# A change to a kernel

A Trainium2 kernel in Tile. Each change is traced through the code before it is run; then its result is given, and at the end why.

## The reference

~~~python
import math
import jax
import jax.numpy as jnp
from jax import lax
import numpy as np
D_MODEL = 1024
BATCH = 1
SEQ = 256
DEPTH = 4
CHUNK = 64
N_MIXERS = 3
N_A = (DEPTH + 2) // 3
N_B = (DEPTH + 1) // 3
N_C = DEPTH // 3
D_FF = 2816
EPS = 1e-6
NEG_INF = -1e30
HEADS_A = 16
HEAD_DIM_A = D_MODEL // HEADS_A
LEFT_CHUNKS = 8
BAND = (LEFT_CHUNKS + 1) * CHUNK
REL_CLIP = 128
GMLP_CHUNK = 128
D_GATE = D_MODEL
GMLP_GROUPS = 8
GMLP_GROUP_DIM = D_GATE // GMLP_GROUPS
HEADS_C = 8
HEAD_DIM_C = D_MODEL // (2 * HEADS_C)
Q_BLOCK = 128
kernel_name = 'hybrid_streaming_interleaved_block'
def rms_norm(x, g):
    xf = x.astype(jnp.float32)
    y = xf * lax.rsqrt(jnp.mean(xf * xf, axis=-1, keepdims=True) + EPS)
    return (y * g.astype(jnp.float32)).astype(x.dtype)
def swiglu(h, w_in, w_out):
    gate, up = jnp.split(h @ w_in, 2, axis=-1)
    return (jax.nn.silu(gate) * up) @ w_out
def mixer_a(h, w_qkv, rel_bias, w_o):
    B, S, D = h.shape
    nc = S // CHUNK
    pad = LEFT_CHUNKS * CHUNK
    q, k, v = jnp.split(h @ w_qkv, 3, axis=-1)
    q = q.reshape(B, nc, CHUNK, HEADS_A, HEAD_DIM_A).transpose(1, 0, 2, 3, 4)
    k = jnp.pad(k.reshape(B, S, HEADS_A, HEAD_DIM_A), ((0, 0), (pad, 0), (0, 0), (0, 0)))
    v = jnp.pad(v.reshape(B, S, HEADS_A, HEAD_DIM_A), ((0, 0), (pad, 0), (0, 0), (0, 0)))
    rel = jnp.clip(pad + jnp.arange(CHUNK)[:, None] - jnp.arange(BAND)[None, :], -REL_CLIP, REL_CLIP) + REL_CLIP
    bias = rel_bias.astype(jnp.float32)[:, rel]
    scale = HEAD_DIM_A ** -0.5
    def one_chunk(args):
        c, qc = args
        start = c * CHUNK
        kb = lax.dynamic_slice_in_dim(k, start, BAND, axis=1)
        vb = lax.dynamic_slice_in_dim(v, start, BAND, axis=1)
        s = jnp.einsum('bqhd,bkhd->bhqk', qc, kb).astype(jnp.float32) * scale + bias
        valid = (start - pad + jnp.arange(BAND)) >= 0
        s = jnp.where(valid, s, NEG_INF)
        p = jax.nn.softmax(s, axis=-1).astype(vb.dtype)
        return jnp.einsum('bhqk,bkhd->bqhd', p, vb)
    o = lax.map(one_chunk, (jnp.arange(nc), q))
    o = o.transpose(1, 0, 2, 3, 4).reshape(B, S, D)
    return o @ w_o
def mixer_b(h, w_in, ln_g, ln_b, w_s, b_s, w_o):
    B, S, _ = h.shape
    n = S // GMLP_CHUNK
    u, v = jnp.split(jax.nn.gelu(h @ w_in, approximate=False), 2, axis=-1)
    vf = v.astype(jnp.float32)
    mu = jnp.mean(vf, axis=-1, keepdims=True)
    var = jnp.mean(jnp.square(vf - mu), axis=-1, keepdims=True)
    v = ((vf - mu) * lax.rsqrt(var + EPS) * ln_g.astype(jnp.float32) + ln_b.astype(jnp.float32)).astype(h.dtype)
    v = v.reshape(B, n, GMLP_CHUNK, GMLP_GROUPS, GMLP_GROUP_DIM)
    causal = jnp.tril(jnp.ones((GMLP_CHUNK, GMLP_CHUNK), dtype=bool))
    w = jnp.where(causal[None], w_s, 0.0)
    sv = jnp.einsum('gts,bnsgc->bntgc', w, v) + b_s.T[None, None, :, :, None]
    y = u * sv.reshape(B, S, D_GATE)
    return y @ w_o
def mixer_c(h, w_qkv, lam, subln_g, w_o, lambda_init):
    B, S, D = h.shape
    nb = S // Q_BLOCK
    q, k, v = jnp.split(h @ w_qkv, 3, axis=-1)
    q = q.reshape(B, nb, Q_BLOCK, HEADS_C, 2, HEAD_DIM_C).transpose(1, 0, 2, 3, 4, 5)
    k = k.reshape(B, S, HEADS_C, 2, HEAD_DIM_C)
    v = v.reshape(B, S, HEADS_C, 2 * HEAD_DIM_C)
    lamf = lam.astype(jnp.float32)
    lam_full = jnp.exp(jnp.sum(lamf[0] * lamf[1])) - jnp.exp(jnp.sum(lamf[2] * lamf[3])) + lambda_init
    slopes = 2.0 ** (-8.0 * (jnp.arange(HEADS_C, dtype=jnp.float32) + 1.0) / HEADS_C)
    kpos = jnp.arange(S)
    scale = HEAD_DIM_C ** -0.5
    def one_block(args):
        blk, qblk = args
        qpos = blk * Q_BLOCK + jnp.arange(Q_BLOCK)
        dist = jnp.abs(qpos[:, None] - kpos[None, :]).astype(jnp.float32)
        alibi = -slopes[:, None, None] * dist
        allowed = kpos[None, :] < (qpos[:, None] // CHUNK + 1) * CHUNK
        s = jnp.einsum('bqhmd,bkhmd->bmhqk', qblk, k).astype(jnp.float32) * scale + alibi
        s = jnp.where(allowed, s, NEG_INF)
        p = jax.nn.softmax(s, axis=-1)
        a = p[:, 0] - lam_full * p[:, 1]
        return jnp.einsum('bhqk,bkhe->bqhe', a.astype(v.dtype), v)
    o = lax.map(one_block, (jnp.arange(nb), q))
    o = o.transpose(1, 0, 2, 3, 4).reshape(B, S, HEADS_C, 2 * HEAD_DIM_C)
    o = rms_norm(o, subln_g) * (1.0 - lambda_init)
    return o.reshape(B, S, D) @ w_o
def setup_inputs(seed: int = 0) -> dict:
    key = jax.random.key(seed)
    ks = jax.random.split(key, 20)
    def nrm(k, shape, scale):
        return jax.random.normal(k, shape, jnp.float32) * scale
    D = D_MODEL
    return {
        'x': nrm(ks[0], (BATCH, SEQ, D), 1.0),
        'norm_g': 1.0 + nrm(ks[1], (DEPTH, 6, D), 0.05),
        'ff1_w_in': nrm(ks[2], (DEPTH, D, 2 * D_FF), D ** -0.5),
        'ff1_w_out': nrm(ks[3], (DEPTH, D_FF, D), D_FF ** -0.5),
        'ff2_w_in': nrm(ks[4], (DEPTH, D, 2 * D_FF), D ** -0.5),
        'ff2_w_out': nrm(ks[5], (DEPTH, D_FF, D), D_FF ** -0.5),
        'a_w_qkv': nrm(ks[6], (N_A, D, 3 * D), D ** -0.5),
        'a_rel_bias': nrm(ks[7], (N_A, HEADS_A, 2 * REL_CLIP + 1), 0.5),
        'a_w_o': nrm(ks[8], (N_A, D, D), D ** -0.5),
        'b_w_in': nrm(ks[9], (N_B, D, 2 * D_GATE), D ** -0.5),
        'b_ln_g': 1.0 + nrm(ks[10], (N_B, D_GATE), 0.05),
        'b_ln_b': nrm(ks[11], (N_B, D_GATE), 0.05),
        'b_w_s': nrm(ks[12], (N_B, GMLP_GROUPS, GMLP_CHUNK, GMLP_CHUNK), GMLP_CHUNK ** -0.5),
        'b_b_s': 1.0 + nrm(ks[13], (N_B, GMLP_GROUPS, GMLP_CHUNK), 0.1),
        'b_w_o': nrm(ks[14], (N_B, D_GATE, D), D_GATE ** -0.5),
        'c_w_qkv': nrm(ks[15], (N_C, D, 3 * D), D ** -0.5),
        'c_lambda': nrm(ks[16], (N_C, 4, HEAD_DIM_C), 0.1),
        'c_subln_g': 1.0 + nrm(ks[17], (N_C, 2 * HEAD_DIM_C), 0.05),
        'c_w_o': nrm(ks[18], (N_C, D, D), D ** -0.5),
    }
def reference(x, norm_g, ff1_w_in, ff1_w_out, ff2_w_in, ff2_w_out, a_w_qkv, a_rel_bias, a_w_o, b_w_in, b_ln_g, b_ln_b, b_w_s, b_b_s, b_w_o, c_w_qkv, c_lambda, c_subln_g, c_w_o):
    for i in range(DEPTH):
        g = norm_g[i]
        x = x + 0.5 * rms_norm(swiglu(rms_norm(x, g[0]), ff1_w_in[i], ff1_w_out[i]), g[1])
        h = rms_norm(x, g[2])
        kind, j = i % N_MIXERS, i // N_MIXERS
        if kind == 0:
            m = mixer_a(h, a_w_qkv[j], a_rel_bias[j], a_w_o[j])
        elif kind == 1:
            m = mixer_b(h, b_w_in[j], b_ln_g[j], b_ln_b[j], b_w_s[j], b_b_s[j], b_w_o[j])
        else:
            lambda_init = 0.8 - 0.6 * math.exp(-0.3 * i)
            m = mixer_c(h, c_w_qkv[j], c_lambda[j], c_subln_g[j], c_w_o[j], lambda_init)
        x = x + rms_norm(m, g[3])
        x = x + 0.5 * rms_norm(swiglu(rms_norm(x, g[4]), ff2_w_in[i], ff2_w_out[i]), g[5])
    return x
_drawn_inputs = setup_inputs
def setup_inputs(seed=0):
    import zlib
    import numpy as np
    out = dict(_drawn_inputs(seed))
    spreads = {}
    factors = {'b_ln_g': 3.789, 'b_ln_b': 3.65}
    for name, (base, spread) in spreads.items():
        noise = np.random.default_rng([zlib.crc32(name.encode()), seed]).standard_normal(out[name].shape)
        drawn = base * np.exp(spread * noise) if base else spread * noise
        out[name] = jnp.asarray(drawn.astype(out[name].dtype))
    for name, factor in factors.items():
        out[name] = (out[name] * factor).astype(out[name].dtype)
    return out
~~~

## The kernel

This version passes the check below.

~~~python
import math
from contextlib import ExitStack
import concourse.bass as bass
import concourse.tile as tile
from concourse import mybir
from concourse._compat import with_exitstack
from concourse.masks import make_identity
F32 = mybir.dt.float32
BF16 = mybir.dt.bfloat16
F32R = mybir.dt.float32r
AF = mybir.ActivationFunctionType
ALU = mybir.AluOpType
AX = mybir.AxisListType
P = 128
D = 1024
S = 256
DEPTH = 4
KD = D // P
DFF = 2816
NJ = DFF // P
EPS = 1e-6
CHUNK = 64
HA = 16
HC = 8
LAMBDA_LAYER = 2
LAMBDA_INIT = 0.8 - 0.6 * math.exp(-0.3 * LAMBDA_LAYER)
WC = 2048
PIECE = 1024
SLOTS = 8
MASKED = -1e30
FAR = 1e32
@with_exitstack
def encoder_trunk_kernel(
    ctx: ExitStack,
    tc: tile.TileContext,
    x_t: bass.AP,
    gains: bass.AP,
    w: bass.AP,
    a_bias: bass.AP,
    b_ln_g: bass.AP,
    b_ln_b: bass.AP,
    b_ws: bass.AP,
    b_bs: bass.AP,
    c_lambda: bass.AP,
    c_subln: bass.AP,
    out: bass.AP,
):
    nc = tc.nc
    const = ctx.enter_context(tc.tile_pool(name="const", bufs=1))
    wpool = ctx.enter_context(tc.tile_pool(name="wpool", bufs=3))
    act = ctx.enter_context(tc.tile_pool(name="act", bufs=1))
    tmp = ctx.enter_context(tc.tile_pool(name="tmp", bufs=2))
    small = ctx.enter_context(tc.tile_pool(name="small", bufs=2))
    pp = ctx.enter_context(tc.tile_pool(name="pp", bufs=3, space=bass.MemoryType.PSUM))
    pst = ctx.enter_context(tc.tile_pool(name="pst", bufs=2, space=bass.MemoryType.PSUM))
    ctx.enter_context(
        tc.manual_schedule(engines={mybir.EngineType.PE, mybir.EngineType.DVE, mybir.EngineType.Activation})
    )
    class Stream:
        def __init__(self):
            self.pieces = {}
            self.raws = []
            self.now = 0
            self.split_next = 0
            self.allowed = SLOTS
            self.held = True
            self.pending = None
        def load(self):
            c = len(self.raws)
            raw = wpool.tile([P, WC], F32, tag="raw", name="w_raw")
            self.raws.append(raw)
            if c > 0:
                nc.sync.dma_start(raw, w[c])
        def split(self):
            i = self.split_next
            self.split_next += 1
            while len(self.raws) <= i // 2:
                self.load()
            raw = self.raws[i // 2][:, (i % 2) * PIECE:(i % 2 + 1) * PIECE]
            hi = wpool.tile([P, PIECE], F32R, tag="hi", name="w_hi", bufs=SLOTS)
            lo = wpool.tile([P, PIECE], F32R, tag="lo", name="w_lo", bufs=SLOTS)
            if i == 0:
                for a in range(0, PIECE, PIECE // 2):
                    self.high(raw, hi, slice(a, a + PIECE // 2))
                    self.low(raw, hi, lo, slice(a, a + PIECE // 2))
            else:
                self.high(raw, hi, slice(0, PIECE))
                self.settle()
                self.pending = (raw, hi, lo, slice(0, PIECE))
            if i % 2 == 1:
                self.raws[i // 2] = None
            self.pieces[i] = (hi, lo)
        def high(self, raw, hi, cols):
            nc.scalar.copy(hi[:, cols], raw[:, cols])
        def low(self, raw, hi, lo, cols):
            nc.vector.tensor_tensor(lo[:, cols], raw[:, cols], hi[:, cols].bitcast(F32), op=ALU.subtract)
        def settle(self):
            if self.pending:
                self.low(*self.pending)
                self.pending = None
        def pump(self, most=None):
            while not self.held and self.split_next < min(self.allowed, 2 * w.shape[0]) and most != 0:
                self.split()
                most = most and most - 1
        def peek(self, ahead=0):
            if self.now + ahead == self.split_next - 1:
                self.settle()
            return self.pieces[self.now + ahead]
        def done(self, n=1, most=None):
            for _ in range(n):
                del self.pieces[self.now]
                self.now += 1
                self.allowed += 1
            self.pump(most)
        def hold(self):
            self.held = True
        def resume(self):
            self.held = False
            self.pump()
    W = Stream()
    def mm3(o, ah, al, bh, bl, start, stop, skip=False):
        nc.tensor.matmul(o, ah, bh, start=start, stop=False, skip_group_check=skip)
        nc.tensor.matmul(o, al, bh, start=False, stop=False, skip_group_check=skip)
        nc.tensor.matmul(o, ah, bl, start=False, stop=stop, skip_group_check=skip)
    def pair():
        return pp.tile([P, 2, 512], F32, tag="pp", name="pp_t")
    def bank():
        return pst.tile([P, 512], F32, tag="pst", name="pst_t")
    xr = act.tile([P, KD, S], F32, tag="xr", name="xr")
    g_sb = const.tile([P, DEPTH, 6, KD], F32, name="g_sb")
    nc.scalar.dma_start(g_sb, gains)
    W.load()
    def load_x(a, b):
        nc.sync.dma_start(xr[:, a:b, :], x_t[:, a:b, :])
    def load_first(a, b):
        nc.sync.dma_start(W.raws[0][:, a:b], w[0][:, a:b])
    load_x(0, 2)
    load_first(0, PIECE // 2)
    load_first(PIECE // 2, PIECE)
    load_x(2, 5)
    load_x(5, KD)
    load_first(PIECE, WC)
    W.load()
    nc.scalar.preload_act_table(AF.Sqrt)
    ident = const.tile([P, P], F32, name="ident")
    make_identity(nc, ident)
    ones = const.tile([P, 2], F32, name="ones")
    nc.vector.memset(ones, 1.0)
    eps_t = const.tile([P, 1], F32, name="eps_t")
    nc.vector.memset(eps_t, EPS)
    filler = const.tile([P, S], BF16, name="filler")
    nc.vector.memset(filler, 1.0)
    for i in (1, 5):
        nc.vector.tensor_scalar_mul(g_sb[:, :, i, :], g_sb[:, :, i, :], 0.5)
    class Warm:
        def __init__(self):
            self.ps = pair()
        def __call__(self, n):
            for _ in range(n):
                nc.tensor.matmul(self.ps[:, 0, 0:S], filler[:, 0:P], filler, start=True, stop=True)
    def column_sums(ps, sq, first, last):
        for h in range(2):
            nc.tensor.matmul(
                ps[:, h:h + 1], sq[:, h * P:(h + 1) * P], ones[:, 0:1],
                start=(first and h == 0), stop=(last and h == 1), skip_group_check=True,
            )
    def inv_sqrt(srcs, n, scale):
        sd = small.tile([P, n], F32, tag=f"sd{n}", name="sd")
        for cols, src, bias in srcs:
            nc.scalar.activation(sd[:, cols], src, AF.Sqrt, bias=bias, scale=scale)
        r = small.tile([P, n], F32, tag=f"rs{n}", name="rs")
        nc.vector.reciprocal(r, sd)
        return r
    def spread(col, ps):
        nc.tensor.matmul(ps, col.broadcast_to([P, P]), ident, start=True, stop=True)
    def spread2(r):
        ps = bank()
        for h in range(2):
            spread(r[:, h:h + 1], ps[:, h * P:(h + 1) * P])
        return ps[:, 0:S]
    class Normed:
        def __init__(self, update, gain):
            self.h = act.tile([P, KD, S], F32R, tag="xh", name="xh")
            self.l = act.tile([P, KD, S], F32R, tag="xl", name="xl")
            acc = tmp.tile([P, 2, S], F32, tag="sqacc", name="sqacc", bufs=1)
            self.acc = acc
            groups = ((0, 1), (1, 2), (2, 4), (4, 6), (6, 8))
            update.multiply(*groups[0])
            for g, (a, b) in enumerate(groups):
                update.add(a, b)
                for k in range(a, b):
                    nc.scalar.activation(self.h[:, k, :], xr[:, k, :], AF.Copy, scale=gain[:, k:k + 1])
                if g > 1:
                    self.square(a - 2)
                if g > 0:
                    self.low(gain, *groups[g - 1])
                if g + 1 < len(groups):
                    update.multiply(*groups[g + 1])
            self.square(KD - 2)
            self.low(gain, *groups[-1])
            nc.vector.tensor_tensor(self.acc, self.acc, self.sq, op=ALU.add)
            nc.vector.tensor_tensor(self.acc[:, 0, :], self.acc[:, 0, :], self.acc[:, 1, :], op=ALU.add)
            W.resume()
        def square(self, a):
            if a == 0:
                nc.scalar.activation(self.acc, xr[:, 0:2, :], AF.Square)
                return
            if a > 2:
                nc.vector.tensor_tensor(self.acc, self.acc, self.sq, op=ALU.add)
            self.sq = tmp.tile([P, 2, S], F32, tag="sq2", name="sq2")
            nc.scalar.activation(self.sq, xr[:, a:a + 2, :], AF.Square)
        def low(self, gain, a, b):
            for k in range(a, b):
                nc.vector.scalar_tensor_tensor(
                    self.l[:, k, :], xr[:, k, :], gain[:, k:k + 1], self.h[:, k, :].bitcast(F32),
                    op0=ALU.mult, op1=ALU.subtract,
                )
        def sums(self, func, keep):
            ps = bank()
            column_sums(ps, self.acc[:, 0, :], True, True)
            if keep:
                self.bias = small.tile([P, 2], F32, tag="epsv", name="epsv", bufs=2)
                nc.vector.tensor_scalar(self.bias, ps[:, 0:2], EPS / D, EPS * EPS, op0=ALU.mult, op1=ALU.add)
            self.tok = inv_sqrt([(slice(0, 2), ps[:, 0:2], eps_t)], 2, 1.0 / D)
            nc.scalar.preload_act_table(func)
        def spread(self):
            ps = spread2(self.tok)
            self.bc = tmp.tile([P, S], F32, tag="rbc", name="rbc", bufs=1)
            nc.scalar.copy(self.bc, ps)
    class Branch:
        def __init__(self, gain):
            self.gain = gain
        def tile_done(self, d, ps):
            if d == 0:
                self.yg = act.tile([P, KD, S], F32, tag="yg", name="yg")
                self.acc = tmp.tile([P, S], F32, tag="ysq", name="ysq", bufs=1)
            sq = tmp.tile([P, S], F32, tag="sq1", name="sq1") if d > 0 else self.acc
            nc.scalar.activation(sq, ps, AF.Square)
            nc.scalar.activation(self.yg[:, d, :], ps, AF.Copy, scale=self.gain[:, d:d + 1])
            if d == KD - 1:
                self.ss = bank()
                column_sums(self.ss, self.acc, True, False)
                self.warm = Warm()
                self.warm(1)
                column_sums(self.ss, sq, False, True)
            elif d > 0:
                nc.vector.tensor_tensor(self.acc, self.acc, sq, op=ALU.add)
        def finish(self, pre=None):
            if pre is None:
                srcs = [(slice(0, 2), self.ss[:, 0:2], eps_t)]
            else:
                srcs = [(slice(h, h + 1), self.ss[:, h:h + 1], pre[:, h:h + 1]) for h in range(2)]
            f = inv_sqrt(srcs, 2, 1.0 / D)
            self.warm(8)
            fb = spread2(f)
            self.warm(12)
            return Update(self.yg, fb)
    class Update:
        def __init__(self, yg, fb):
            self.yg, self.fb, self.t = yg, fb, {}
        def multiply(self, a, b):
            t = tmp.tile([P, 2, S], F32, tag="upd", name="upd")[:, 0:b - a, :]
            nc.vector.tensor_tensor(
                t, self.yg[:, a:b, :], self.fb.unsqueeze(1).broadcast_to([P, b - a, S]), op=ALU.mult
            )
            self.t[a] = t
        def add(self, a, b):
            nc.vector.tensor_tensor(xr[:, a:b, :], xr[:, a:b, :], self.t.pop(a), op=ALU.add)
    LARGE = {"h0": 4 * D, "h1": 2 * D, "l0": 2 * D, "l1": 4 * D}
    def large(tag, shape, dtype=F32):
        t = act.tile([P, LARGE[tag]], dtype, tag=tag, name=tag)
        n = math.prod(shape)
        return t[:, 0:n].rearrange("p (a b) -> p a b", a=shape[0]) if len(shape) > 1 else t[:, 0:n]
    def blocks(piece):
        return [part.rearrange("p (k c) -> p k c", k=KD) for part in piece]
    def project_pair(n, together, between=lambda piece: None, finish=lambda ps: None):
        ps = pair()
        if together:
            ws = [blocks(W.peek(i)) for i in range(4)]
            for k in range(KD):
                for xs in (n.h, n.l):
                    for i in range(4):
                        o = ps[:, i // 2, i % 2 * S:(i % 2 + 1) * S]
                        for part in ws[i] if xs is n.h else ws[i][:1]:
                            nc.tensor.matmul(
                                o, part[:, k, :], xs[:, k, :], start=(k == 0 and i % 2 == 0 and xs is n.h and part is ws[i][0]),
                                stop=(k == KD - 1 and xs is n.l), skip_group_check=True,
                            )
            W.done(4, 2)
        else:
            for i in range(4):
                wh, wl = blocks(W.peek())
                for k in range(KD):
                    mm3(
                        ps[:, i // 2, i % 2 * S:(i % 2 + 1) * S], wh[:, k, :], wl[:, k, :], n.h[:, k, :], n.l[:, k, :],
                        start=(k == 0), stop=(k == KD - 1),
                    )
                between(i)
                if i == 3:
                    finish(ps)
                W.done(1, 2)
        return ps
    def ffn(l, which, update):
        n = Normed(update, g_sb[:, l, 4 * which, :])
        hs = [large(tag, (n, S), F32R) for tag, n in (("h0", 16), ("h1", 6), ("l0", 8), ("l1", 14))]
        def hidden(k, n=1):
            h, l = (hs[0], k) if k < 16 else (hs[1], k - 16), (hs[2], k) if k < 8 else (hs[3], k - 8)
            return [t[:, a:a + n, :] for t, a in (h, l)]
        first = l == 0 and which == 0
        def gate(jp, ps):
            gs = tmp.tile([P, 2, S], F32, tag="gs", name="gs")
            nc.vector.tensor_tensor(gs, ps[:, :, 0:S], n.bc.unsqueeze(1).broadcast_to([P, 2, S]), op=ALU.mult)
            nc.scalar.activation(gs, gs, AF.Silu)
            hf = tmp.tile([P, 2, S], F32, tag="hf", name="hf", bufs=3)
            nc.vector.tensor_tensor(hf, ps[:, :, S:2 * S], gs, op=ALU.mult)
            hh, hl = hidden(2 * jp, 2)
            nc.scalar.copy(hh, hf)
            nc.vector.tensor_tensor(hl, hf, hh.bitcast(F32), op=ALU.subtract)
        held = [None]
        def between(jp):
            def at(i):
                if jp == 1 and i == 0:
                    n.sums(AF.Silu, keep=True)
                if jp == 1 and i == 1:
                    n.spread()
                    gate(0, held[0])
            return at
        for jp in range(NJ // 2):
            ps = project_pair(n, jp == 0 and not first, between(jp))
            if jp == 0:
                held[0] = ps
            else:
                gate(jp, ps)
        nc.scalar.preload_act_table(AF.Sqrt)
        br = Branch(g_sb[:, l, 4 * which + 1, :])
        b = 0
        for d in range(KD):
            o = pair()[:, 0, 0:S]
            for k in range(NJ):
                wh, wl = blocks(W.peek())
                hh, hl = hidden(k)
                mm3(o, wh[:, b, :], wl[:, b, :], hh[:, 0, :], hl[:, 0, :], start=(k == 0), stop=(k == NJ - 1))
                b += 1
                if b == KD:
                    if d == KD - 1 and k == NJ - 1:
                        W.hold()
                    W.done()
                    b = 0
            br.tile_done(d, o)
        return br.finish(n.bias)
    def project_out(parts, gain, between=lambda k: None):
        br = Branch(gain)
        ws = [blocks(W.peek(e)) for e in range(4)]
        os = [ps[:, e, 0:S] for ps in (pair(), pair()) for e in range(2)]
        for k in range(KD):
            between(k)
            oh, ol = parts(k)
            for (wh, wl), o in zip(ws, os):
                nc.tensor.matmul(o, wh[:, k, :], oh, start=(k == 0), stop=False, skip_group_check=True)
                nc.tensor.matmul(o, wl[:, k, :], oh, start=False, stop=False, skip_group_check=True)
            for (wh, wl), o in zip(ws, os):
                nc.tensor.matmul(o, wh[:, k, :], ol, start=False, stop=(k == KD - 1), skip_group_check=True)
            if k >= 4:
                W.pump(1)
        W.done(4, 2)
        for d in range(4):
            br.tile_done(d, os[d])
        for d in range(4, KD):
            o = pair()[:, 0, 0:S]
            wh, wl = blocks(W.peek())
            for k in range(KD):
                oh, ol = parts(k)
                mm3(o, wh[:, k, :], wl[:, k, :], oh, ol, start=(k == 0), stop=(k == KD - 1))
            if d == KD - 1:
                W.hold()
            br.tile_done(d, o)
            W.done(1, 2 if d < KD - 2 else 0)
        return br.finish()
    def joined(early, outs):
        def parts(k, n=None):
            return [x[:, k % 4] if n is None else x[:, k % 4:k % 4 + n] for x in (early if k < 4 else outs)]
        return parts
    class Wide:
        def __init__(self, n, done):
            self.n, self.done = n, done
        def block(self, piece, kk):
            wh, wl = [part.rearrange("p (k c) -> p k c", k=2)[:, kk % 2, :] for part in piece]
            for xs, ws, first in ((self.n.h, wh, True), (self.n.h, wl, False), (self.n.l, wh, False)):
                for t in range(2):
                    nc.tensor.matmul(
                        self.ps[:, t, :], xs[:, kk, t * P:(t + 1) * P], ws,
                        start=(kk == 0 and first), stop=(kk == KD - 1 and xs is self.n.l), skip_group_check=True,
                    )
        def run(self, between=lambda q: None, most=2):
            self.ps = pair()
            for q in range(4):
                for kk in (2 * q, 2 * q + 1):
                    self.block(W.peek(), kk)
                if q == 3:
                    self.done()
                between(q)
                W.done(1, most)
    BLOCKS = ((0, 0), (1, 1), (1, 0))
    def scale_qk(n, ps):
        qk = tmp.tile([P, 4, S], F32, tag="qk", name="qk")
        nc.vector.tensor_tensor(
            qk, ps.rearrange("p e (u t) -> p (e u) t", u=2), n.bc.unsqueeze(1).broadcast_to([P, 4, S]), op=ALU.mult
        )
        return qk
    def scores(q, k):
        sc = pair()
        for n, (qt, kt) in enumerate(BLOCKS):
            for m in range(2):
                rows = slice(m * 64, (m + 1) * 64)
                nc.tensor.matmul(
                    sc[:, m, n * P:(n + 1) * P], q[rows, qt * P:(qt + 1) * P], k[rows, kt * P:(kt + 1) * P],
                    start=True, stop=True,
                )
        return sc
    def soft_exp(s, scale):
        nm = small.tile([P, 2, 2], F32, tag="nm", name="nm")
        nc.vector.tensor_reduce(nm[:, :, 0], s[:, :, 0:P], axis=AX.X, op=ALU.max, negate=True)
        nc.vector.tensor_reduce(nm[:, :, 1], s[:, :, P:3 * P], axis=AX.X, op=ALU.max, negate=True)
        if scale != 1.0:
            nc.vector.tensor_scalar_mul(nm, nm, scale)
        sums = small.tile([P, 2, 2], F32, tag="sums", name="sums")
        e = tmp.tile([P, 2, 3 * P], F32, tag="hf", name="ex", bufs=3)
        for m in range(2):
            for qt, cols in ((0, slice(0, P)), (1, slice(P, 3 * P))):
                nc.scalar.activation(
                    e[:, m, cols], s[:, m, cols], AF.Exp, bias=nm[:, m, qt:qt + 1], scale=scale,
                    accum_out=sums[:, m, qt:qt + 1],
                )
        return e, sums
    def inverse(sums):
        r = small.tile([P, 2, 2], F32, tag="rsum", name="rsum")
        nc.vector.reciprocal(r, sums)
        return r
    def transpose_probs(p, dst):
        ps = bank()
        for blk, at in ((0, 0), (2, 1), (1, 2)):
            nc.tensor.transpose(ps[:, at * P:(at + 1) * P], p[:, blk * P:(blk + 1) * P], ident)
        nc.scalar.copy(dst, ps[:, 0:3 * P])
    def attention(n, softmax, transposes, v_done, mix, prepare=lambda: None):
        wide = Wide(n, lambda: None)
        wide.run()
        ps_v = wide.ps
        qk, sc, pending, probs = {}, [], {}, {}
        def early(j):
            if j == 0:
                n.sums(AF.Exp, keep=False)
                v_done(0, ps_v)
            if j == 1:
                n.spread()
            if j == 2:
                prepare()
        def finish(t):
            probs[t] = pending.pop(t)()
        def quarter(i, j):
            if j == 0:
                sc.extend(scores(qk[i][:, 2 * e, :], qk[i][:, 2 * e + 1, :]) for e in range(2))
            if j in (1, 2) and i > 0:
                transposes(2 * i - 3 + j, probs.pop(2 * i - 3 + j))
            if j in (0, 1):
                pending[2 * i + j] = softmax(2 * i + j, sc.pop(0))
            if j in (1, 3):
                finish(2 * i + j // 2)
        def scaled(i):
            def at(ps):
                qk[i] = scale_qk(n, ps)
            return at
        project_pair(n, False, early, scaled(0))
        last = KD // 2 - 1
        for i in range(last):
            project_pair(n, False, lambda j: quarter(i, j), scaled(i + 1))
        def late(j):
            quarter(last, j)
            mix(j)
        wide.done = lambda: v_done(1, wide.ps)
        wide.run(late, 0)
        def rest():
            for e in range(2):
                transposes(2 * last + e, probs.pop(2 * last + e))
        return rest
    def mixer_a(l, i, update):
        n = Normed(update, g_sb[:, l, 2, :])
        pt = []
        for tag, heads in (("h0", 10), ("h1", 4)):
            t = large(tag, (heads, 3 * P))
            pt += [t[:, h, :] for h in range(heads)]
        t = act.tile([P, 2, 3 * P], F32, tag="yg", name="pt")
        pt += [t[:, h, :] for h in range(2)]
        rest = large("l1", (4 * D,))
        v = rest[:, 2 * D:4 * D].rearrange("p (t c) -> p t c", t=2)
        bias = [large("l0", (2 * D,)), rest[:, 0:2 * D]]
        bias = [b.rearrange("p (h b k) -> p h b k", h=HA // 2, b=2) for b in bias]
        for a in range(0, HA, 4):
            b = bias[a // 8][:, a % 8:a % 8 + 4]
            nc.scalar.dma_start(b, a_bias[i, :, a:a + 4])
            nc.gpsimd.memset(b[0:CHUNK, :, 0, CHUNK:P], MASKED)
        def softmax(t, sc):
            s = tmp.tile([P, 2, 3 * P], F32, tag="gs", name="s")
            b = bias[t // 4][:, 2 * t % 8:2 * t % 8 + 2]
            nc.vector.scalar_tensor_tensor(
                s[:, :, 0:P], sc[:, :, 0:P], 0.125, b[:, :, 0, :], op0=ALU.mult, op1=ALU.add
            )
            nc.vector.scalar_tensor_tensor(
                s[:, :, P:3 * P], sc[:, :, P:3 * P], 0.125, b.rearrange("p h b k -> p h (b k)"),
                op0=ALU.mult, op1=ALU.add,
            )
            ex, sums = soft_exp(s, 1.0)
            def finish():
                r = inverse(sums)
                for m in range(2):
                    nc.vector.tensor_scalar_mul(ex[:, m, 0:P], ex[:, m, 0:P], r[:, m, 0:1])
                    nc.vector.tensor_scalar_mul(ex[:, m, P:3 * P], ex[:, m, P:3 * P], r[:, m, 1:2])
                return ex
            return finish
        def transposes(t, ex):
            for m in range(2):
                transpose_probs(ex[:, m, :], pt[2 * t + m])
        def v_done(c, ps):
            for t in range(2):
                nc.scalar.activation(v[:, t, c * 512:(c + 1) * 512], ps[:, t, :], AF.Copy, scale=n.tok[:, t:t + 1])
        early, outs = [], []
        def apply(tp):
            ps = pair()
            for e in range(2):
                for m in range(2):
                    h = 2 * (tp + e) + m
                    rows, cols = slice(m * 64, (m + 1) * 64), slice(h * 64, (h + 1) * 64)
                    nc.tensor.matmul(ps[rows, e, 0:S], v[:, 0, cols], pt[h][:, 0:S], start=True, stop=False)
                    nc.tensor.matmul(ps[rows, e, P:S], v[:, 1, cols], pt[h][:, S:3 * P], start=False, stop=True)
            return ps[:, :, 0:S]
        parts = joined(early, outs)
        def split(tp, src):
            oh, ol = parts(tp, 2)
            nc.scalar.copy(oh, src)
            nc.vector.tensor_tensor(ol, src, oh.bitcast(F32), op=ALU.subtract)
        def mix(j):
            if j == 0:
                t = large("l0", (KD, S), F32R)
                early.extend((t[:, 0:4], t[:, 4:8]))
            if j in (0, 2):
                split(j, apply(j))
        def between(k):
            if k == 0:
                outs.extend(
                    act.tile([P, 4, S], F32R, tag=tag, name=name) for tag, name in (("xh", "oh"), ("xl", "ol"))
                )
            if k == 1:
                late()
            if k == 2:
                split(4, apply(4))
            if k == 3:
                split(6, apply(6))
            if k == 6:
                nc.scalar.preload_act_table(AF.Sqrt)
        late = attention(n, softmax, transposes, v_done, mix)
        return project_out(parts, g_sb[:, l, 3, :], between)
    def mixer_b(l, i, update):
        n = Normed(update, g_sb[:, l, 2, :])
        v = large("l0", (2, D))
        mb = large("l1", (4, D))
        lng, lnb = mb[:, 0, :], mb[:, 1, :]
        bs, ws = [mb[:, a, :].rearrange("p (g t) -> p g t", g=KD) for a in (2, 3)]
        nc.scalar.dma_start(ws, b_ws[i])
        nc.scalar.dma_start(lng, b_ln_g[i].unsqueeze(0).broadcast_to([P, D]))
        nc.scalar.dma_start(lnb, b_ln_b[i].unsqueeze(0).broadcast_to([P, D]))
        nc.scalar.dma_start(mb[:, 2, :], b_bs[i].unsqueeze(0).broadcast_to([P, D]))
        nc.gpsimd.affine_select(
            ws, ws, pattern=[[0, KD], [1, P]], compare_op=ALU.is_ge, fill=0.0, base=0, channel_multiplier=-1
        )
        st = small.tile([P, 2, 2, 6], F32, tag="bnst", name="bnst", bufs=1)
        mv = small.tile([P, 2, 2], F32, tag="mv", name="mv", bufs=1)
        def v_done(c, ps):
            for t in range(2):
                nc.scalar.activation(v[:, t, c * 512:(c + 1) * 512], ps[:, t, :], AF.Gelu, scale=n.tok[:, t:t + 1])
                nc.vector.bn_stats(st[:, t, c, :], v[:, t, c * 512:(c + 1) * 512])
        wide = Wide(n, lambda: None)
        wide.run()
        ps_v = wide.ps
        def between(q):
            if q == 0:
                n.sums(AF.Gelu, keep=False)
            if q == 1:
                n.spread()
                v_done(0, ps_v)
        wide.done = lambda: v_done(1, wide.ps)
        wide.run(between)
        for t in range(2):
            nc.vector.bn_aggr(mv[:, t, :], st[:, t, :, :])
        r = inv_sqrt([(slice(0, 2), mv[:, :, 1], eps_t)], 2, 1.0)
        nc.scalar.preload_act_table(AF.Gelu)
        us = act.tile([P, KD, S], F32, tag="yg", name="us")
        y = mb[:, 0:2, :].rearrange("p a (g t) -> p (a g) t", t=S)
        oh, ol = large("h0", (KD, S), F32R), large("h1", (KD, S), F32R)
        def split(jp):
            js = slice(2 * jp, 2 * jp + 2)
            nc.vector.tensor_tensor(y[:, js, :], y[:, js, :], us[:, js, :], op=ALU.mult)
            nc.scalar.copy(oh[:, js, :], y[:, js, :])
            nc.vector.tensor_tensor(ol[:, js, :], y[:, js, :], oh[:, js, :].bitcast(F32), op=ALU.subtract)
        def mix(jp):
            ps = pair()
            for e in range(2):
                g = 2 * jp + e
                for t in range(2):
                    nc.tensor.matmul(
                        ps[:, e, t * P:(t + 1) * P], v[:, t, g * P:(g + 1) * P], ws[:, g, :], start=True, stop=True
                    )
            for e in range(2):
                g = 2 * jp + e
                nc.vector.tensor_tensor(
                    y[:, g, :].rearrange("p (n t) -> p n t", n=2), ps[:, e, 0:S].rearrange("p (n t) -> p n t", n=2),
                    bs[:, g:g + 1, :].broadcast_to([P, 2, P]), op=ALU.add,
                )
        for jp in range(KD // 2):
            ps = pair()
            for e in range(2):
                wh, wl = blocks(W.peek())
                for k in range(KD):
                    mm3(ps[:, e, 0:S], wh[:, k, :], wl[:, k, :], n.h[:, k, :], n.l[:, k, :], start=(k == 0), stop=(k == KD - 1))
                if e == 0 and jp < 2:
                    t = jp
                    nc.vector.tensor_scalar(
                        v[:, t, :], v[:, t, :], mv[:, t, 0:1], r[:, t:t + 1], op0=ALU.subtract, op1=ALU.mult
                    )
                    nc.vector.tensor_tensor(v[:, t, :], v[:, t, :], lng, op=ALU.mult)
                    nc.vector.tensor_tensor(v[:, t, :], v[:, t, :], lnb, op=ALU.add)
                if jp >= 2:
                    mix(2 * (jp - 2) + e)
                    if (jp, e) != (3, 1):
                        split(2 * (jp - 2) + e)
                W.done(1, 2 if jp < 3 else 0)
            u = us[:, 2 * jp:2 * jp + 2, :]
            nc.vector.tensor_tensor(u, ps[:, :, 0:S], n.bc.unsqueeze(1).broadcast_to([P, 2, S]), op=ALU.mult)
            nc.scalar.activation(u, u, AF.Gelu)
        split(3)
        nc.scalar.preload_act_table(AF.Sqrt)
        return project_out(lambda k: (oh[:, k, :], ol[:, k, :]), g_sb[:, l, 3, :])
    def mixer_c(l, i, update):
        n = Normed(update, g_sb[:, l, 2, :])
        pt = large("h0", (HC, 3 * P))
        early, outs = large("h1", (KD, S), F32R), []
        early = [early[:, 0:4], early[:, 4:8]]
        v = large("l0", (2, D))
        mb = large("l1", (4 * D,))
        o = mb[:, 0:2 * D].rearrange("p (g t c) -> p g t c", g=4, t=2)
        dist = mb[:, 2 * D:2 * D + 3 * P].rearrange("p (b k) -> p b k", b=3)
        for b, (qt, kt) in enumerate(BLOCKS):
            nc.gpsimd.iota(
                dist[:, b, :], pattern=[[-1, P]], base=(qt - kt) * P, channel_multiplier=1,
                allow_small_or_imprecise_dtypes=True,
            )
        nc.scalar.activation(dist, dist, AF.Abs)
        nc.gpsimd.memset(dist[0:CHUNK, 0:2, CHUNK:P], FAR)
        lam_in = mb[:, 3 * D:3 * D + 2 * P]
        nc.scalar.dma_start(lam_in, c_lambda[i].unsqueeze(0).broadcast_to([P, 256]))
        lam_in = lam_in.rearrange("p (a b d) -> p a b d", a=2, b=2)
        lam_p = mb[:, 3 * D + 2 * P:3 * D + 3 * P].rearrange("p (a d) -> p a d", a=2)
        sub_g = small.tile([P, 1], F32, tag="sub_g", name="sub_g", bufs=1)
        nc.scalar.dma_start(sub_g, c_subln[i])
        lam = small.tile([P, 1], F32, tag="lam", name="lam", bufs=1)
        def prepare():
            nc.vector.tensor_tensor(lam_p, lam_in[:, :, 0, :], lam_in[:, :, 1, :], op=ALU.mult)
            lam_e = small.tile([P, 2], F32, tag="lam_e", name="lam_e", bufs=1)
            nc.vector.reduce_sum(lam_e, lam_p, axis=AX.X)
            nc.scalar.activation(lam_e, lam_e, AF.Exp)
            nc.vector.tensor_tensor(lam, lam_e[:, 0:1], lam_e[:, 1:2], op=ALU.subtract)
            nc.vector.tensor_scalar_add(lam, lam, LAMBDA_INIT)
            nc.vector.tensor_scalar_mul(sub_g, sub_g, 1.0 - LAMBDA_INIT)
        def softmax(h, sc):
            slope = 2.0 ** (-8.0 * (h + 1) / HC)
            s = tmp.tile([P, 2, 3 * P], F32, tag="gs", name="s")
            nc.vector.scalar_tensor_tensor(
                s, dist.rearrange("p b k -> p (b k)").unsqueeze(1).broadcast_to([P, 2, 3 * P]), -8.0 * slope,
                sc[:, :, 0:3 * P], op0=ALU.mult, op1=ALU.add,
            )
            ex, sums = soft_exp(s, 0.125)
            def finish():
                r = inverse(sums)
                rl = small.tile([P, 2], F32, tag="rl", name="rl")
                nc.vector.tensor_scalar_mul(rl, r[:, 1, :], lam)
                for qt, cols in ((0, slice(0, P)), (1, slice(P, 3 * P))):
                    nc.vector.tensor_scalar_mul(ex[:, 1, cols], ex[:, 1, cols], rl[:, qt:qt + 1])
                    nc.vector.scalar_tensor_tensor(
                        ex[:, 0, cols], ex[:, 0, cols], r[:, 0, qt:qt + 1], ex[:, 1, cols], op0=ALU.mult, op1=ALU.subtract
                    )
                return ex
            return finish
        def transposes(h, ex):
            transpose_probs(ex[:, 0, :], pt[:, h, :])
        def v_done(c, ps):
            for t in range(2):
                nc.scalar.activation(v[:, t, c * 512:(c + 1) * 512], ps[:, t, :], AF.Copy, scale=n.tok[:, t:t + 1])
        def apply(g):
            ps = pair()[:, :, 0:2 * P]
            for t in range(2):
                for e in range(2):
                    cols = slice((2 * g + e) * P, (2 * g + e + 1) * P)
                    dst = ps[:, t, e * P:(e + 1) * P]
                    nc.tensor.matmul(dst, pt[:, 2 * g + e, t * P:(t + 1) * P], v[:, 0, cols], start=True, stop=(t == 0))
                    if t == 1:
                        nc.tensor.matmul(dst, pt[:, 2 * g + e, S:3 * P], v[:, 1, cols], start=False, stop=True)
            sq = tmp.tile([P, 2, 2 * P], F32, tag="upd", name="sqo")
            nc.scalar.activation(sq, ps, AF.Square)
            nc.scalar.copy(o[:, g], ps)
            nc.vector.reduce_sum(ss[:, 4 * g:4 * g + 4], sq.rearrange("p t (e c) -> p (t e) c", e=2), axis=AX.X)
        def normed(a, b):
            r = inv_sqrt([(slice(0, 4 * (b - a)), ss[:, 4 * a:4 * b], eps_t)], 4 * (b - a), 1.0 / P)
            for g in range(a, b):
                og = o[:, g].rearrange("p t (e c) -> p (t e) c", e=2)
                rg = r[:, 4 * (g - a):4 * (g - a) + 4]
                nc.vector.tensor_tensor(og, og, rg.unsqueeze(2).broadcast_to([P, 4, P]), op=ALU.mult)
        parts = joined(early, outs)
        def split(g):
            ps = bank()
            for e in range(2):
                for t in range(2):
                    nc.tensor.transpose(ps[:, (2 * e + t) * P:(2 * e + t + 1) * P], o[:, g, t, e * P:(e + 1) * P], ident)
            oh, ol = parts(2 * g, 2)
            ps = ps.rearrange("p (e t) -> p e t", e=2)
            nc.scalar.activation(oh, ps, AF.Copy, scale=sub_g)
            nc.vector.scalar_tensor_tensor(ol, ps, sub_g, oh.bitcast(F32), op0=ALU.mult, op1=ALU.subtract)
        def mix(j):
            if j < 2:
                apply(j)
            if j == 2:
                nc.scalar.preload_act_table(AF.Sqrt)
                normed(0, 2)
            if j == 3:
                split(0)
                split(1)
        def between(k):
            if k == 0:
                outs.extend(
                    act.tile([P, 4, S], F32R, tag=tag, name=name) for tag, name in (("xh", "oh"), ("xl", "ol"))
                )
            if k == 1:
                apply(2)
                late()
            if k == 2:
                apply(3)
                normed(2, 3)
                normed(3, 4)
            if k == 3:
                split(2)
            if k == 5:
                split(3)
        ss = small.tile([P, 16], F32, tag="sso", name="sso", bufs=1)
        late = attention(n, softmax, transposes, v_done, mix, prepare)
        return project_out(parts, g_sb[:, l, 3, :], between)
    mixers = (mixer_a, mixer_b, mixer_c)
    def update(a, b):
        if a in (1, 2):
            W.split()
    update.multiply = lambda a, b: None
    update.add = update
    for l in range(DEPTH):
        update = ffn(l, 0, update)
        update = mixers[l % 3](l, l // 3, update)
        update = ffn(l, 1, update)
    update.multiply(0, 2)
    for a in range(0, KD, 2):
        if a + 2 < KD:
            update.multiply(a + 2, a + 4)
        update.add(a, a + 2)
        nc.sync.dma_start(out[:, a:a + 2, :], xr[:, a:a + 2, :])
def _lay_out(i):
    import numpy as np
    def rows(a):
        return np.ascontiguousarray(a)
    def narrow(w):
        return w.reshape(KD, P, KD // 2, 2, P).transpose(2, 1, 3, 0, 4).reshape(-1, P, WC)
    def wide(w):
        return w.reshape(2, 4, P, 2, 512).transpose(3, 0, 2, 1, 4).reshape(-1, P, WC)
    def two(w, tiles):
        return w.reshape(KD, P, 2, tiles, P).transpose(3, 1, 2, 0, 4).reshape(-1, P, WC)
    def deep(w):
        return w.reshape(NJ, P, KD, P).transpose(2, 0, 1, 3).reshape(-1, 16, P, P).transpose(0, 2, 1, 3).reshape(-1, P, WC)
    def attn(w):
        v = wide(w[:, 2 * D:])
        return [v[:2], two(w[:, :2 * D], KD), v[2:]]
    parts = []
    for l in range(DEPTH):
        j = l // 3
        parts += [two(i["ff1_w_in"][l], NJ), deep(i["ff1_w_out"][l])]
        if l % 3 == 0:
            parts += attn(i["a_w_qkv"][j]) + [narrow(i["a_w_o"][j])]
        elif l % 3 == 1:
            parts += [wide(i["b_w_in"][j][:, D:]), narrow(i["b_w_in"][j][:, :D]), narrow(i["b_w_o"][j])]
        else:
            parts += attn(i["c_w_qkv"][j]) + [narrow(i["c_w_o"][j])]
        parts += [two(i["ff2_w_in"][l], NJ), deep(i["ff2_w_out"][l])]
    rel = np.arange(P)[:, None] - np.arange(P)[None, :]
    rel = np.stack([np.clip(rel, -128, 128), np.clip(rel + P, -128, 128)], axis=1) + 128
    bias = i["a_rel_bias"][:, :, rel].transpose(0, 2, 1, 3, 4)
    return {
        "x_t": rows(i["x"].reshape(S, KD, P).transpose(2, 1, 0)),
        "gains": rows(i["norm_g"].reshape(DEPTH, 6, KD, P).transpose(3, 0, 1, 2)),
        "w": np.concatenate(parts),
        "a_bias": rows(bias),
        "b_ln_g": rows(i["b_ln_g"]),
        "b_ln_b": rows(i["b_ln_b"]),
        "b_ws": rows(i["b_w_s"].transpose(0, 3, 1, 2)),
        "b_bs": rows(i["b_b_s"].reshape(-1, D)),
        "c_lambda": rows(i["c_lambda"].reshape(-1, 256)),
        "c_subln": rows(i["c_subln_g"].reshape(-1, P, 1)),
    }
def kernel(**inputs):
    import numpy as np
    import concourse.bacc as bacc
    from concourse.bass_utils import run_bass_kernel_spmd
    laid = _lay_out({k: np.asarray(v) for k, v in inputs.items()})
    nc = bacc.Bacc("TRN2", target_bir_lowering=False, num_devices=1)
    arrays, args = {}, []
    for name, a in laid.items():
        arrays[f"in_{name}"] = a
        args.append(nc.dram_tensor(f"in_{name}", a.shape, mybir.dt.from_np(a.dtype), kind="ExternalInput").ap())
    args.append(nc.dram_tensor("out_y", (P, KD, S), F32, kind="ExternalOutput").ap())
    with tile.TileContext(nc) as tc:
        encoder_trunk_kernel(tc, *args)
    r = run_bass_kernel_spmd(nc, [arrays], core_ids=[0])
    y = r.results[0]["out_y"]
    return np.ascontiguousarray(y.transpose(2, 1, 0)).reshape(1, S, D)
~~~

## The check

Each version is built for the chip and then run in the instruction-level simulator with its race detector on. The run must end, and the outputs must be finite and agree with the reference within bounds. A version can fail by a data race, a semaphore race, a deadlock, NaN or inf, wrong values, a read of memory that it has not written, or a refusal by the build. The simulator fills memory that was never written with NaN and refuses most reads of bytes that still belong to an earlier tile. Tile gives a tile its slot at its first write; tiles of one tag take their slots in the order in which the code first writes them, while other ready work may be reordered; a deadlock over slots is found when the kernel is built.

## Change 1, to the kernel above

~~~diff
--- before.py
+++ after.py
@@ -111,6 +111,8 @@
                 del self.pieces[self.now]
                 self.now += 1
                 self.allowed += 1
+            if most == 0:
+                self.settle()
             self.pump(most)
         def hold(self):
             self.held = True
@@ -362,9 +364,10 @@
                 nc.tensor.matmul(o, wh[:, k, :], ol, start=False, stop=(k == KD - 1), skip_group_check=True)
             if k >= 4:
                 W.pump(1)
-        W.done(4, 2)
+        W.settle()
         for d in range(4):
             br.tile_done(d, os[d])
+        W.done(4, 2)
         for d in range(4, KD):
             o = pair()[:, 0, 0:S]
             wh, wl = blocks(W.peek())
@@ -374,7 +377,7 @@
             if d == KD - 1:
                 W.hold()
             br.tile_done(d, o)
-            W.done(1, 2 if d < KD - 2 else 0)
+            W.done(1, max(0, KD - 2 - d))
         return br.finish()
     def joined(early, outs):
         def parts(k, n=None):
@@ -396,9 +399,9 @@
             for q in range(4):
                 for kk in (2 * q, 2 * q + 1):
                     self.block(W.peek(), kk)
+                between(q)
                 if q == 3:
                     self.done()
-                between(q)
                 W.done(1, most)
     BLOCKS = ((0, 0), (1, 1), (1, 0))
     def scale_qk(n, ps):
@@ -474,8 +477,18 @@
         for i in range(last):
             project_pair(n, False, lambda j: quarter(i, j), scaled(i + 1))
         def late(j):
-            quarter(last, j)
+            if j == 0:
+                sc.extend(scores(qk[last][:, 2 * e, :], qk[last][:, 2 * e + 1, :]) for e in range(2))
+            if j < 2:
+                transposes(2 * last - 2 + j, probs.pop(2 * last - 2 + j))
+            if j == 0:
+                for t in (2 * last, 2 * last + 1):
+                    pending[t] = softmax(t, sc.pop(0))
+            if j == 1:
+                finish(2 * last)
             mix(j)
+            if j == 2:
+                finish(2 * last + 1)
         wide.done = lambda: v_done(1, wide.ps)
         wide.run(late, 0)
         def rest():
@@ -627,14 +640,16 @@
                     )
                     nc.vector.tensor_tensor(v[:, t, :], v[:, t, :], lng, op=ALU.mult)
                     nc.vector.tensor_tensor(v[:, t, :], v[:, t, :], lnb, op=ALU.add)
+                if e == 1:
+                    u = us[:, 2 * jp:2 * jp + 2, :]
+                    nc.vector.tensor_tensor(u, ps[:, :, 0:S], n.bc.unsqueeze(1).broadcast_to([P, 2, S]), op=ALU.mult)
+                    nc.scalar.activation(u, u, AF.Gelu)
                 if jp >= 2:
                     mix(2 * (jp - 2) + e)
-                    if (jp, e) != (3, 1):
-                        split(2 * (jp - 2) + e)
-                W.done(1, 2 if jp < 3 else 0)
-            u = us[:, 2 * jp:2 * jp + 2, :]
-            nc.vector.tensor_tensor(u, ps[:, :, 0:S], n.bc.unsqueeze(1).broadcast_to([P, 2, S]), op=ALU.mult)
-            nc.scalar.activation(u, u, AF.Gelu)
+                    if jp + e > 2:
+                        split(jp + e - 3)
+                W.done(1, 2 if jp < 2 else 0)
+        split(2)
         split(3)
         nc.scalar.preload_act_table(AF.Sqrt)
         return project_out(lambda k: (oh[:, k, :], ol[:, k, :]), g_sb[:, l, 3, :])
@@ -661,13 +676,14 @@
         sub_g = small.tile([P, 1], F32, tag="sub_g", name="sub_g", bufs=1)
         nc.scalar.dma_start(sub_g, c_subln[i])
         lam = small.tile([P, 1], F32, tag="lam", name="lam", bufs=1)
+        eps_s = small.tile([P, 4, 2, 2], F32, tag="eps_s", name="eps_s", bufs=1)
         def prepare():
             nc.vector.tensor_tensor(lam_p, lam_in[:, :, 0, :], lam_in[:, :, 1, :], op=ALU.mult)
             lam_e = small.tile([P, 2], F32, tag="lam_e", name="lam_e", bufs=1)
             nc.vector.reduce_sum(lam_e, lam_p, axis=AX.X)
             nc.scalar.activation(lam_e, lam_e, AF.Exp)
-            nc.vector.tensor_tensor(lam, lam_e[:, 0:1], lam_e[:, 1:2], op=ALU.subtract)
-            nc.vector.tensor_scalar_add(lam, lam, LAMBDA_INIT)
+            nc.vector.tensor_tensor(lam, lam_e[:, 1:2], lam_e[:, 0:1], op=ALU.subtract)
+            nc.vector.tensor_scalar_add(lam, lam, -LAMBDA_INIT)
             nc.vector.tensor_scalar_mul(sub_g, sub_g, 1.0 - LAMBDA_INIT)
         def softmax(h, sc):
             slope = 2.0 ** (-8.0 * (h + 1) / HC)
@@ -678,13 +694,15 @@
             )
             ex, sums = soft_exp(s, 0.125)
             def finish():
-                r = inverse(sums)
-                rl = small.tile([P, 2], F32, tag="rl", name="rl")
-                nc.vector.tensor_scalar_mul(rl, r[:, 1, :], lam)
+                r = small.tile([P, 2], F32, tag="rl", name="rl")
+                nc.vector.reciprocal(r, sums[:, 1, :])
+                nc.vector.scalar_tensor_tensor(r, r, lam, sums[:, 0, :], op0=ALU.mult, op1=ALU.mult)
+                nc.vector.scalar_tensor_tensor(
+                    eps_s[:, h // 2, :, h % 2], sums[:, 0, :], P * EPS, sums[:, 0, :], op0=ALU.mult, op1=ALU.mult
+                )
                 for qt, cols in ((0, slice(0, P)), (1, slice(P, 3 * P))):
-                    nc.vector.tensor_scalar_mul(ex[:, 1, cols], ex[:, 1, cols], rl[:, qt:qt + 1])
                     nc.vector.scalar_tensor_tensor(
-                        ex[:, 0, cols], ex[:, 0, cols], r[:, 0, qt:qt + 1], ex[:, 1, cols], op0=ALU.mult, op1=ALU.subtract
+                        ex[:, 0, cols], ex[:, 1, cols], r[:, qt:qt + 1], ex[:, 0, cols], op0=ALU.mult, op1=ALU.add
                     )
                 return ex
             return finish
@@ -707,7 +725,10 @@
             nc.scalar.copy(o[:, g], ps)
             nc.vector.reduce_sum(ss[:, 4 * g:4 * g + 4], sq.rearrange("p t (e c) -> p (t e) c", e=2), axis=AX.X)
         def normed(a, b):
-            r = inv_sqrt([(slice(0, 4 * (b - a)), ss[:, 4 * a:4 * b], eps_t)], 4 * (b - a), 1.0 / P)
+            cols = slice(4 * a, 4 * b)
+            eps = eps_s.rearrange("p g t e -> p (g t e)")
+            nc.vector.tensor_tensor(ss[:, cols], ss[:, cols], eps[:, cols], op=ALU.add)
+            r = inv_sqrt([(slice(0, 4 * (b - a)), ss[:, cols], 0.0)], 4 * (b - a), 1.0 / P)
             for g in range(a, b):
                 og = o[:, g].rearrange("p t (e c) -> p (t e) c", e=2)
                 rg = r[:, 4 * (g - a):4 * (g - a) + 4]
@@ -730,18 +751,18 @@
                 normed(0, 2)
             if j == 3:
                 split(0)
-                split(1)
         def between(k):
             if k == 0:
                 outs.extend(
                     act.tile([P, 4, S], F32R, tag=tag, name=name) for tag, name in (("xh", "oh"), ("xl", "ol"))
                 )
             if k == 1:
+                split(1)
                 apply(2)
                 late()
             if k == 2:
+                normed(2, 3)
                 apply(3)
-                normed(2, 3)
                 normed(3, 4)
             if k == 3:
                 split(2)
~~~

### Trace

1. The hunks in order.
 - `done`: calls `settle()` when `most == 0`. Touches the `raw`, `hi` and `lo` tags.
 - `project_out`: `W.settle()` precedes the first four `tile_done` calls, and `W.done(4, 2)` follows them. The late pump count becomes `max(0, KD - 2 - d)`.
 - `Wide.run`: `between(q)` precedes `self.done()`.
 - `attention.late`: both last softmaxes run at j = 0, the transposes one quarter earlier, the last `finish` at j = 2. Tags `hf`, `sums`, `gs`, `pp`.
 - `mixer_b`: the gated `u` moves inside e = 1, and `split` gets a new condition and index. No pumps from jp = 2.
 - `mixer_c`: new `eps_s`, `lam` negated, probabilities left scaled by the first sum, `normed` adds `eps_s`, `split(1)` and `normed(2, 3)` move.

2. Does any `peek` find a missing piece? Let r = `split_next - now`. After `resume`, r is 8. In attention the second wide runs `W.done(1, 0)` four times, leaving r = 4, enough for `peek(0..3)`. The pumps at k = 4..7 give 8, and `done(4, 2)` gives 6. Then d = 4 gives 7, d = 5 gives 7, d = 6 gives 6, and d = 7 gives 5 while held. The next `resume` refills. In `mixer_b`, jp = 0, 1 keep 8 and jp = 2, 3 leave 4, again enough. No key is missing.

3. Does the earlier `settle` read a lost tile? `pending` holds its own raw, hi and lo. The lo slot belongs to piece i-8, whose matmuls come earlier in program order. The added `settle` calls happen before any later load of `raw`. After settling, `pending` is None, so `peek` does not repeat it. Closed.

4. `Wide.run` order. Work at q = 3 now precedes `v_done(1)`. In `mixer_a`, `mix(2)` calls `apply(2)` for heads 4..7, columns 256..511, which `v_done(0)` wrote. In `mixer_c`, `mix(3)` is `split(0)`, which reads `o`. The second half of `v` is first read in `project_out`, after `v_done(1)`. Closed.

5. Slots in `late`, with last = 3. On entry, `probs` holds 4 and 5, two `hf` tiles. At j = 0, `transposes(4)` is the last reader of one, leaving one live, and softmax 6 and 7 then make three. The tag has `bufs=3`. `sums` holds 6 and 7, with two buffers and nothing else pending. Two `gs` tiles serve two softmaxes. In PSUM there are `wide.ps` and two score pairs, three slots; both score pairs are read before `apply(0)` writes its own. At j = 1, `transposes(5)` and `finish(6)` run, at j = 2 `finish(7)`, and `rest` pops 6 and 7. `mixer_a` places `early` in `l0`, whose bias serves t < 4 only, while softmax 6 and 7 read `bias[1]` in `l1`. No cycle appears.

6. `mixer_c` arithmetic. `lam` is now e1 - e0 - LAMBDA_INIT, the negative of the full lambda. `r` is lam * s0 / s1, and `ex[:, 0]` becomes e0 + r * e1, which is s0 times the wanted row. The sum of squares therefore grows by s0 squared. `eps_s` holds P * EPS * s0^2, and scaling by 1/P gives EPS * s0^2, so the factor cancels in the norm. `eps_s[:, h // 2, :, h % 2]` flattens to (g t e), the order of `ss` from "p (t e) c". Heads 0..3 are finished before `normed(0, 2)`, 4 and 5 before `normed(2, 3)`, and 6 at j = 1 and 7 at j = 2 before `normed(3, 4)`. Every byte read is written first.

7. `split(1)` at k = 1 writes parts 2 and 3, and k = 2 reads them first. `normed(2, 3)` needs `apply(2)`, done at k = 1. During `apply` the two `os` pairs plus one make three `pp` slots. Closed.

8. Space is tight, so it is added. `wpool`: 3 * 8192 + 16 * 4096 = 90112. `act`: 8192 + 16384 + 8192 + 49152 = 81920. `tmp`: 2048 + 4096 + 1024 + 1024 + 2048 + 4096 + 6144 + 9216 + 8192 = 37888. `const`: 768 + 512 + 512 + 32 + 32 = 1856. `small`, padded to 32 bytes, was 992 and is 1056 with the 64 bytes of `eps_s`. The total is 212832 against 212992 bytes, the 208 KiB that the Trainium skill's SBUF page leaves after the descriptor scratch. It fits with almost nothing to spare, though any bytes the builder reserves for itself are not printed.

9. Operands. The new `scalar_tensor_tensor` calls read SBUF with a `[P, 1]` scalar or an immediate and write fp32 SBUF. The float bias 0.0 on Sqrt is an immediate, which the Trainium skill's ScalarE page allows. Nothing is refused here.

10. `mixer_b`, moved `u`. At e = 1 both halves of `ps` are complete, so `us` for jp is valid and earlier than before. `mix` takes a second pair within three slots. `y` overlays `lng` and `lnb`, last read at jp = 1, while the first `mix` is at jp = 2. Order is sound.

11. `mixer_b`, the splits. Does each index run exactly once? The code is `if jp + e > 2:` then `split(jp + e - 3)`, inside `jp >= 2`.
 - (2, 0): `mix(0)`, sum 2, no split.
 - (2, 1): `mix(1)`, sum 3, `split(0)`.
 - (3, 0): `mix(2)`, sum 3 again, `split(0)` again.
 - (3, 1): `mix(3)`, sum 4, `split(1)`.
 - After the loop: `split(2)`, `split(3)`.
 Index 0 runs twice.

12. Is a repeat harmless? `split` begins by writing `y[:, js, :]` from `y[:, js, :]` times `us[:, js, :]`, in place. The second call multiplies again, with no `mix(0)` between to rebuild `y`. Blocks 0 and 1 thus hold sv * u * u, and `oh` and `ol` are rewritten from that. The reference wants `u * sv`. A quarter of the gated channels enter `project_out` wrong. The following norm rescales each token as a whole and cannot undo a per-channel factor.

13. Is it raced or hidden? All these steps are ordered by tracked accesses, so the doubled factor is the same on every schedule. Values stay finite, since u is a GELU output of moderate size. Layer 1 adds the wrong normalized branch to `xr` at unit scale, and later layers carry it.

14. Weighing: the stream, slot, PSUM and `mixer_c` changes close, and the space total leaves a thin margin. The duplicate `split(0)` is certain and breaks no ordering rule, so the forecast is a finished run whose finite output differs from the reference well beyond rounding.

Verdict before the run: it gives wrong values (chance of passing: 2 in 100).

### Result

The version gave wrong values.

~~~text
output 0 (1, 256, 1024): relative error 2.020e-01 (under 2e-2 is asked for); farthest at (0, 37, 858): 0.8261086940765381 for -2.2089593410491943
~~~

## Trying a fix

Steps 11 and 12 found this fault: the doubled `split(0)` in `mixer_b`. The finite relative error of 2.020e-01 against the 2e-2 asked for fits it, as do 0.8261 and -2.2090 at (0, 37, 858). The guard must admit each index once.

~~~diff
--- before.py
+++ after.py
@@ -647,5 +647,5 @@
                 if jp >= 2:
                     mix(2 * (jp - 2) + e)
-                    if jp + e > 2:
+                    if e == 1:
                         split(jp + e - 3)
                 W.done(1, 2 if jp < 2 else 0)
~~~

With e = 1, `split(jp + e - 3)` gives index 0 at jp = 2 and 1 at jp = 3; the calls after the loop give 2 and 3. Each index follows both its `mix` and its `u`. Only one duplicated call disappears, so no tile or byte is added, and the failing run already finished. The remaining risk is a value fault in `mixer_c` hidden under the large error, but its scaling and epsilon cancel when recounted. Chance of passing: 94 in 100.

The patched version passed the check.

The pass bears out that the doubled `split(0)` was the fault, and with it gone the other hunks give values within bounds together, though no run tested one alone; the patched version was not run on a chip. The patch cures the fault and keeps every moved step. It drops only the call at (3, 0), which repeated index 0; `split(1)` stays at (3, 1), where the failing version had it. Another place to mend is the index, `2 * (jp - 2) + e - 1`, with the trailing `split(2)` removed.

## Why change 1 failed

The deciding rule comes from the code: an in-place product must be applied once per slice, after the `mix` that builds the slice and the GELU that fills `us`. Before the change, `split(2 * (jp - 2) + e)` for every pair but (3, 1), with `split(3)` after the loop, gave each index once: 0 to 2 straight after their own `mix`, and 3 after the loop, once the last `u` was written. A chip executing the failing program would compute the same doubled factor (not run).

The trace in hindsight. The forecast was right. Step 11 decided it by listing the four (jp, e) pairs, and step 12 showed that the repeat is not harmless. Recounted: two of eight blocks is a quarter of the channels, and the space total is 90112 + 81920 + 37888 + 1856 + 1056 = 212832.

Step 8 left open whether the builder reserves more bytes. The result settles that these tiles fit, since the kernel built and ran. The failing run also ended with no race, deadlock or unwritten read reported for the slot, stream and `mixer_c` changes. The patched version passed with those changes unaltered, so their values together are within bounds too. The trace named no second fault, and the runs showed none.

To carry over. When a change delays a step that updates a buffer in place inside a nested loop, list the index it receives for every (outer, inner) pair plus the calls after the loop. Confirm each index occurs exactly once, since `jp + e` repeats values where `2 * (jp - 2) + e` does not.
